# A change to a kernel

A Trainium2 kernel in raw Bass. Each change is traced through the code before it is run; then its result is given, and at the end why.

## The inputs

From the reference program:

~~~python
D_MODEL = 1024
BATCH = 1
SEQ = 256
DEPTH = 2
D_MIX = D_MODEL
CONV_CH = D_MIX // 2
SGU_CH = D_MIX - CONV_CH
CONV_GROUPS = 8
SGU_HEADS = 4
SGU_HEAD_DIM = SGU_CH // SGU_HEADS
CONV_WIDTH = 31
CHUNK = 128
D_IN = 2 * CONV_CH + 2 * SGU_CH
D_FF = 2816
N_EXPERTS = 8
TOP_K = 2
N_DENSE = (DEPTH + 1) // 2
N_MOE = DEPTH // 2
EPS = 1e-6
DEPTH_2 = 1
N_META = 16
BLOCK = 128
PAD = BLOCK - N_META
HEAD_DIM = 64
SB_HEADS = 8
SB_WIDTH = SB_HEADS * HEAD_DIM
SWA_Q_HEADS = 16
SWA_KV_HEADS = 2
SWA_GROUP = SWA_Q_HEADS // SWA_KV_HEADS
SWA_WIDTH = SWA_Q_HEADS * HEAD_DIM
SWA_KV_WIDTH = SWA_KV_HEADS * HEAD_DIM
WINDOW = 128
ROPE_THETA = 10000.0
RMS_EPS = 1e-6
SPLITS = (SB_WIDTH, SB_WIDTH, SB_WIDTH, SWA_WIDTH, SWA_KV_WIDTH, SWA_KV_WIDTH, SB_WIDTH, SWA_WIDTH, D_MODEL, D_MODEL)
IN_COLS = sum(SPLITS)
_drawn_inputs = setup_inputs
def setup_inputs(seed=0):
    out = dict(first_inputs(seed))
    for name, value in second_inputs(seed + 1).items():
        if name != "x":
            out[name + "_2"] = value
    return out
def setup_inputs(seed=0):
    import zlib
    import numpy as np
    out = dict(_drawn_inputs(seed))
    spreads = {}
    factors = {'conv_nb': 3.478,
     'sgu_nb': 3.863,
     'norm_gain_2': 7.977,
     'attn_sinks_2': 8.0,
     'final_norm_gain_2': 2.707}
    for name, (base, spread) in spreads.items():
        noise = np.random.default_rng([zlib.crc32(name.encode()), seed]).standard_normal(out[name].shape)
        drawn = base * np.exp(spread * noise) if base else spread * noise
        out[name] = __import__('jax').numpy.asarray(drawn.astype(out[name].dtype))
    for name, factor in factors.items():
        out[name] = (out[name] * factor).astype(out[name].dtype)
    return out
~~~

## The kernel

This version passes the check below. Parts that the changes do not touch are left out, as marked.

~~~python
import numpy as np
import concourse.bass as bass
from concourse import mybir
F32 = mybir.dt.float32
F32R = mybir.dt.float32r
BF16 = mybir.dt.bfloat16
I32 = mybir.dt.int32
ALU = mybir.AluOpType
ACT = mybir.ActivationFunctionType
AX = mybir.AxisListType
P = 128
T = 256
NB = T // P
D = 1024
KT = D // P
CC = 512
CT = CC // P
ZC = 4 * CC
TAPS = 31
SH = 4
FF = 2816
FT = FF // P
NE = 8
EPS = 1e-6
ITEMS = NE + (2 * T) // (P + 1)
NEG = -1e30
RAWS, SPLITS = 4, 3
RAWSB = 3
SLOT = 3072
MIX_CHUNKS = 12
FFN_CHUNKS = 24
TW = 352
HALF = FF // 2
HT = FT // 2
PIECES = ((0, 512), (512, 1024), (1024, HALF))
LAYER_CHUNKS = MIX_CHUNKS + FFN_CHUNKS
MOE0 = LAYER_CHUNKS + MIX_CHUNKS
SLOTB = 2560
BCH_IN, BCH_SB, BCH_SW, BCH_OUT = 20, 2, 4, 4
Q2W = 320
META = 16
HD = 64
SBH, SWH, KVH = 8, 16, 2
SBW = SBH * HD
SWW = SWH * HD
KVW = KVH * HD
O_SBQ, O_SBK, O_SBV, O_SWQ = 0, 512, 1024, 1536
O_SWK, O_SWV, O_SBZ, O_SWZ = 2560, 2688, 2816, 3328
O_GSB, O_GSW = 4352, 5376
IN2 = 6400
QKV = O_SBZ
def constants():
    i = np.arange(P)
    ident = np.eye(P)
    iota = np.tile(i[None, :], (P, 1))
    small = np.concatenate([ident, iota], 1)
    causal = (i[:, None] <= i[None, :]).astype(float)
    group = (i[:, None] // 64 == i[None, :] // 64) / 64.0
    centre = ident - group
    mean8 = np.zeros((P, CT, 8))
    spread8 = np.zeros((P, CT, P))
# ... lines 62 to 66 left out
    before = (i[:, None] < i[None, :]).astype(float)
    e = np.arange(NE)
    earlier = np.tile((e[None, :] < e[:, None]).astype(float).reshape(1, -1), (P, 1))
    route = np.concatenate([before, np.ones((P, P)), earlier, np.tile(e[None, :], (P, 1))], 1)
# ... lines 71 to 78 left out
    def angles(pos):
        a = pos.astype(np.float32)[:, None] * inv.astype(np.float32)[None, :]
        c, s = np.cos(a), np.sin(a)
        return np.concatenate([c, c], 1), np.concatenate([-s, s], 1)
# ... lines 83 to 89 left out
def model_program(nc, a, out):
    at = [((nc.sbuf_base + 63) // 64) * 64]
    size = {F32: 4, F32R: 4, I32: 4, BF16: 2}
    def nbytes(shape, dt):
        return (int(np.prod(shape[1:])) * size[dt] + 31) // 32 * 32
    def place(name, shape, dt, cursor=None):
        cur = at if cursor is None else cursor
        t = nc.alloc_sbuf_tensor_at(name, list(shape), dt, offset=cur[0])
        cur[0] += nbytes(shape, dt)
        return t
# ... lines 100 to 113 left out
    small = place("small", [P, 2 * P], F32)
    ident, iota = small[:, 0:P], small[:, P:2 * P]
    eps = place("eps", [P, 1], F32)
    sumsq = place("sumsq", [P, NB], F32)
# ... lines 118 to 162 left out
    eT_lo = place("eT_lo", [P, FT, P], F32R, cur)
    eh = place("eh", [P, FF], F32, cur)
    xn_hi = place("xn_hi", [P, NB, D], F32R, cur)
    xn_lo = place("xn_lo", [P, NB, D], F32R, cur)
# ... lines 167 to 177 left out
    xs = nc.dram_tensor("xs", ((ITEMS + 1) * P, D), F32, kind="Internal").ap()
    ys = nc.dram_tensor("ys", (ITEMS * P, D), F32, kind="Internal").ap()
# ... lines 180 to 182 left out
    before, ones = croute[:, 0:P], croute[:, P:2 * P]
# ... lines 184 to 202 left out
    which = place("which", [P, 3, NE], F32, cur)
# ... lines 204 to 260 left out
    ps = nc.alloc_psum_tensor("ps", [P, 8, 512], F32)
    TP = (4, 5)
    DOWN = (6, 7, 0, 1)
    def f(t):
        return t.bitcast(F32)
    def sem(name):
        return nc.alloc_semaphore(name)
    w_landed = [sem(f"w_landed{s}") for s in range(RAWS)]
    hi_made, lo_made, w_used = sem("hi_made"), sem("lo_made"), sem("w_used")
    wb_landed = [sem(f"wb_landed{s}") for s in range(RAWSB)]
    bhi_made, blo_made, bw_used = sem("bhi_made"), sem("blo_made"), sem("bw_used")
# ... lines 272 to 274 left out
    small_landed, gain_b_landed = sem("small_landed"), sem("gain_b_landed")
# ... lines 276 to 307 left out
    tp_filled, tp_hi, tp_freed = sem("tp_filled"), sem("tp_hi"), sem("tp_freed")
    esilu_made, emult_made = sem("esilu_made"), sem("emult_made")
    Z_ORDER = (1, 0, 3, 2)
    DVE_TILES = (0, 1, 3)
    PE_TILE = 2
    OUT_ROWS = (4, 6, 0, 2)
    def down_tiles(d):
        return range(3 * d, min(3 * d + 3, FT))
    def half_tiles(d):
        first = HT * (d // 4) + 3 * (d % 4)
        return range(first, min(first + 3, HT * (d // 4 + 1)))
    def words(c):
        if c >= MOE0:
            j = (c - MOE0) % FFN_CHUNKS
            return 2 * HALF if j < 16 else D * len(half_tiles(j - 16))
        j = c % LAYER_CHUNKS - MIX_CHUNKS
        if j < 0:
            return 2048
        return 8 * TW if j < 16 else D * len(down_tiles(j - 16))
    def mixer_source(l, j):
        if j < 8:
            q, kh = Z_ORDER[j // 2], j % 2
            return a["w_in"][l, kh * 512:kh * 512 + 512, q * CC:q * CC + CC].rearrange("(t p) n -> p t n", p=P)
        k = OUT_ROWS[j - 8]
        return a["w_out"][l, k * P:(k + 2) * P, :].rearrange("(t p) n -> p t n", p=P)
    def ffn_source(j):
        if j < 16:
            w = a["ffn_wg"] if j % 2 == 0 else a["ffn_wu"]
            q = j // 2
            return w[0, :, q * TW:q * TW + TW].rearrange("(t p) n -> p t n", p=P)
        t = down_tiles(j - 16)
        return a["ffn_wd"][0, t[0] * P:(t[-1] + 1) * P, :].rearrange("(t p) n -> p t n", p=P)
    wg_v = a["moe_wg"].rearrange("l e (t p) n -> (l e) p t n", p=P)
    wu_v = a["moe_wu"].rearrange("l e (t p) n -> (l e) p t n", p=P)
    wd_v = a["moe_wd"].rearrange("l e (t p) n -> (l e) p t n", p=P)
    def expert_source(e, j):
        if j < 16:
            g, k = j // 4, 2 * (j % 4)
            w = wg_v if g % 2 == 0 else wu_v
            first = HALF * (g // 2)
            return w[e, :, k:k + 2, first:first + HALF]
        t = half_tiles(j - 16)
        return wd_v[e, :, t[0]:t[-1] + 1, :]
    def chunk(i, j):
        return MOE0 + FFN_CHUNKS * i + j
    def slot_view(ring, s, rows, width, kt=None):
        return ring[:, s, 0:rows * width].rearrange("p (t n) -> p t n", t=rows)
    def load(sp, c, src):
        if c >= RAWS:
            sp.wait_ge(lo_made, c - RAWS + 1)
        rows, width = src.shape[1], src.shape[2]
        sp.dma_start(slot_view(raw, c % RAWS, rows, width), src).then_inc(w_landed[c % RAWS], 16)
    def load_item(sp, i, j, src):
        sp.wait_ge(lo_made, chunk(i, j - RAWS + 1))
        rows, width = src.shape[1], src.shape[2]
        sp.dma_start(slot_view(raw, j % RAWS, rows, width), src).then_inc(w_landed[j % RAWS], 16)
    def make_high(act, c):
        act.wait_ge(w_landed[c % RAWS], 16 * (c // RAWS + 1))
        if c >= SPLITS:
            act.wait_ge(w_used, c - SPLITS + 1)
        n = words(c)
        nc.scalar.activation(high[:, c % SPLITS, 0:n], raw[:, c % RAWS, 0:n], ACT.Copy).then_inc(hi_made, 1)
    def make_high_item(act, i, j):
        act.wait_ge(w_landed[j % RAWS], 16 * (MOE0 // RAWS + j // RAWS + 1) + i * (16 * FFN_CHUNKS // RAWS))
        act.wait_ge(w_used, chunk(i, j - SPLITS + 1))
        n = words(chunk(0, j))
        nc.scalar.activation(high[:, j % SPLITS, 0:n], raw[:, j % RAWS, 0:n], ACT.Copy).then_inc(hi_made, 1)
    def make_low(dve, c):
        dve.wait_ge(hi_made, c + 1)
        n = words(c)
        nc.vector.tensor_tensor(low[:, c % SPLITS, 0:n], raw[:, c % RAWS, 0:n], f(high[:, c % SPLITS, 0:n]),
                                ALU.subtract).then_inc(lo_made, 1)
    def make_low_item(dve, i, j):
        dve.wait_ge(hi_made, chunk(i, j + 1))
        n = words(chunk(0, j))
        nc.vector.tensor_tensor(low[:, j % SPLITS, 0:n], raw[:, j % RAWS, 0:n], f(high[:, j % SPLITS, 0:n]),
                                ALU.subtract).then_inc(lo_made, 1)
    def keep_warm(bank, count):
        for _ in range(count):
            nc.tensor.transpose(ps[:, bank, 0:P], ident, ident)
    def three(out, xh, xl, wh, wl, first, last):
        nc.tensor.matmul(out, xh, wh, start=first, stop=False)
        nc.tensor.matmul(out, xh, wl, start=False, stop=False)
        return nc.tensor.matmul(out, xl, wh, start=False, stop=last)
    def row_product(hT, lT, tiles, s, acc_of, blocks, first, last, rings=None, done=None):
        hr, lr = rings or (high, low)
        wh, wl = (slot_view(r, s, len(tiles), D) for r in (hr, lr))
        def products(n, t, b):
            for half in range(2):
                c = slice(half * 512, half * 512 + 512)
                mm = three(ps[:, acc_of(b, half), :], hT[:, t, b * P:b * P + P], lT[:, t, b * P:b * P + P],
                           wh[:, n, c], wl[:, n, c], first and n == 0, last and n == len(tiles) - 1)
            return mm
        if done is not None:
            for b in range(blocks):
                for n, t in enumerate(tiles):
                    mm = products(n, t, b)
                if b < blocks - 1:
                    mm.then_inc(done, 1)
            return mm
        for n, t in enumerate(tiles):
            for b in range(blocks):
                mm = products(n, t, b)
        return mm
    BATCHES = ((0, 4), (4, 8), (8, 11), (11, 15), (15, 19), (19, 22))
    BATCH_BANKS = (6, 7, 6, 0, 1, 0)
    FILLS = 8
    X_AFTER = {20: (0, 1), 21: (1, 0)}
    AFTER_T = {9: 0, 10: 1, 11: 2, 17: 3, 18: 4, 19: 5}
    def fill_no(i, pos):
        return FILLS * i + pos
    def batch_of(tile):
        return next(n for n, (lo, hi) in enumerate(BATCHES) if lo <= tile < hi)
    NORMS = 7
    xm_landed, meta_sum, meta_std, meta_made = sem("xm_landed"), sem("meta_sum"), sem("meta_std"), sem("meta_made")
    mt_zero, mt_filled, mt_hi_made, mt_lo_made = sem("mt_zero"), sem("mt_filled"), sem("mt_hi_made"), sem("mt_lo_made")
    masks_made = sem("masks_made")
    bz_read, meta_read = sem("bz_read"), sem("meta_read")
    rope_made, qk_filled, qk_made = sem("rope_made"), sem("qk_filled"), sem("qk_made")
    sbz_filled, sb_log_made, sb_m_made, sbs_filled, sb_w_made, sbo_filled, sbo_made = (
        sem("sbz_filled"), sem("sb_log_made"), sem("sb_m_made"), sem("sbs_filled"), sem("sb_w_made"),
        sem("sbo_filled"), sem("sbo_made"))
    sc_filled, max_made, prob_made, sink_made, den_made = (
        sem("sc_filled"), sem("max_made"), sem("prob_made"), sem("sink_made"), sem("den_made"))
    pt_filled, pt_act, pt_dve, pv_done, swo_made = (
        sem("pt_filled"), sem("pt_act"), sem("pt_dve"), sem("pv_done"), sem("swo_made"))
    block_ready, swz_made = sem("block_ready"), sem("swz_made")
    ot_filled, ot_hi, ot_lo = sem("ot_filled"), sem("ot_hi"), sem("ot_lo")
    merged_made, x2_made, out_written = sem("merged_made"), sem("x2_made"), sem("out_written")
    upto, minus_ones = csec[:, 0:P], csec[:, P:2 * P]
    ANG = 2 * P + P + 4 * P
    def angle(n, which):
        return csec[:, ANG + 2 * HD * n + HD * which:ANG + 2 * HD * n + HD * which + HD]
    def words_b(c):
        return KT * Q2W if c < BCH_IN else 2 * D
    META_TILES = {1: (192, 320, 0), 2: (0, 320, 128), 3: (0, 320, 448), 4: (0, 256, 768), 8: (0, 256, 1024)}
    META_ORDER = sorted(META_TILES)
    SBO, SWO = O_SBQ, O_SWQ
    def gate_pieces(q):
        out = []
        for func, start, width, target in ((ACT.Silu, O_SBZ, SBW, lambda b: z_sb[:, b, :]), (ACT.Silu, O_SWZ, SWW, lambda b: z_sw[:, b, :]),
                                           (ACT.Sigmoid, O_GSB, D, lambda b: gsig[:, 0, b, :]),
                                           (ACT.Sigmoid, O_GSB + D, D, lambda b: gsig[:, 1, b, :])):
            lo, hi = max(start, q * Q2W), min(start + width, (q + 1) * Q2W)
            if lo < hi:
                out.append((func, lo - q * Q2W, hi - q * Q2W, [target(b)[:, lo - start:hi - start] for b in range(NB)]))
        return out
    SW_FIRST = 13
    SB_BANKS = (2, 2, 0, 2)
    SB_META = (4, 4, 5, 4)
    def sw_place(n):
        return 2 * (n % 2) + n // 4, (n // 2 % 2) * T
    def merge_bank(b, half):
        return 2 + 2 * b + half
    def second_loads(sp, n_items):
        sp.wait_ge(w_used, chunk(n_items, 0) - 4)
        sp.dma_start(xm[:, :], a["meta_tokens_2"]).then_inc(xm_landed, 16)
        sp.dma_start(gain_b[:, :], a["norm_gain_2"][0:1, :].to_broadcast([P, D])).then_inc(gain_b_landed, 16)
        sp.wait_ge(lo_made, chunk(n_items, 0))
        for c in range(BCH_IN + BCH_SB + BCH_SW + BCH_OUT):
            if c >= RAWSB:
                sp.wait_ge(blo_made, c - RAWSB + 1)
            if c < BCH_IN:
                src = a["w_in_2"][0, :, c * Q2W:c * Q2W + Q2W].rearrange("(t p) n -> p t n", p=P)
            else:
                n = c - BCH_IN
                w, n = ((a["w_branch_sb_2"], n) if n < BCH_SB else (a["w_branch_swa_2"], n - BCH_SB)
                        if n < BCH_SB + BCH_SW else (a["w_out_2"], n - BCH_SB - BCH_SW))
                src = w[0, 2 * n * P:(2 * n + 2) * P, :].rearrange("(t p) n -> p t n", p=P)
            sp.dma_start(slot_view(rawb, c % RAWSB, src.shape[1], src.shape[2]), src).then_inc(wb_landed[c % RAWSB], 16)
        for b in range(NB):
            sp.wait_ge(xn_made, 2 * NORMS - 1 + b)
            sp.dma_start(out[0, b * P:b * P + P, :], xn[:, b, :]).then_inc(out_written, 16)
        sp.wait_ge(out_written, 32)
    def second_small_loads(pool):
        pool.memset(f(mT_hi[:, :, :]), 0.0).then_inc(mt_zero, 1)
        pool.memset(f(mT_lo[:, :, :]), 0.0).then_inc(mt_zero, 1)
        pool.wait_ge(region_free, 1)
        pool.memset(sbkTm[:, :, :, :], 0.0).then_inc(mt_zero, 1)
        pool.dma_start(csec[:, :], a["c_second"]).then_inc(second_landed, 16)
        pool.dma_start(sinks[:, :], a["attn_sinks_2"][0:1, :].to_broadcast([P, SWH])).then_inc(second_landed, 16)
        pool.wait_ge(second_landed, 32)
        pool.tensor_copy(sbm[:, :], csec[:, 2 * P:3 * P]).then_inc(masks_made, 1)
        pool.tensor_copy(swm[:, :, :], csec[:, 3 * P:7 * P].rearrange("p (b n) -> p b n", b=NB)).then_inc(masks_made, 1)
        pool.tensor_copy(identb[:, :], ident).then_inc(masks_made, 1)
    def second_scalar(act, n_items, prepare, norm_std, xt_high):
        steps = [0]
        def step(ins):
            steps[0] += 1
            ins.then_inc(act_steps, 1)
            act.wait_ge(act_steps, steps[0])
        made = [0]
        def high_upto(c):
            while made[0] <= min(c, 29):
                c1 = made[0]
                act.wait_ge(wb_landed[c1 % RAWSB], 16 * (c1 // RAWSB + 1))
                if c1 >= SPLITS:
                    act.wait_ge(bw_used, c1 - SPLITS + 1)
                n = words_b(c1)
                nc.scalar.activation(highb[:, c1 % SPLITS, 0:n], rawb[:, c1 % RAWSB, 0:n], ACT.Copy).then_inc(bhi_made, 1)
                made[0] += 1
# ... lines 509 to 535 left out
        def read_block(q, b, bank):
            for func, lo, hi, targets in gate_pieces(q):
                ins = nc.scalar.activation(targets[b], ps[:, bank, lo:hi], func)
            ins.then_inc(bz_read, 1)
        def read_tile(q):
            act.wait_ge(bw_used, q + 1)
            for b in range(NB):
                read_block(q, b, 2 * (q % 2) + b)
# ... lines 544 to 564 left out
        def sb_log(p):
            s, meta = SB_BANKS[p], SB_META[p]
            act.wait_ge(sbz_filled, p + 1)
            if p:
                act.wait_ge(sb_m_made, 2 * p)
            nc.scalar.activation(sb_a[:, :, :], ps[:, s:s + 2, 0:3 * P], ACT.Abs)
            step(nc.scalar.activation(sb_am[:, :], ps[0:META, meta, :], ACT.Abs))
            nc.scalar.activation(sb_a[:, :, :], sb_a[:, :, :], ACT.Exp, scale=-1.0)
            step(nc.scalar.activation(sb_am[:, :], sb_am[:, :], ACT.Exp, scale=-1.0))
            nc.scalar.activation(sb_a[:, :, :], sb_a[:, :, :], ACT.Ln, bias=one[:, 0:1]).then_inc(sb_log_made, 1)
            nc.scalar.activation(sb_am[:, :], sb_am[:, :], ACT.Ln, bias=one[0:META, 0:1]).then_inc(sb_log_made, 1)
        def sb_weights(p):
            s, meta = SB_BANKS[p], SB_META[p]
            act.wait_ge(sbs_filled, p + 1)
            if p:
                act.wait_ge(sbo_filled, p)
            nc.scalar.activation(sb_w[:, :, :], ps[:, s:s + 2, 0:3 * P], ACT.Exp).then_inc(sb_w_made, 1)
            nc.scalar.activation(sb_wm[:, :], ps[0:META, meta, :], ACT.Exp).then_inc(sb_w_made, 1)
# ... lines 583 to 641 left out
        norm_std(6, 1)
    def second_vector(dve, n_items, step, norm_sum, norm_apply, xt_low):
        made = [0]
        def low_upto(c):
            while made[0] <= min(c, 29):
                c1 = made[0]
                dve.wait_ge(bhi_made, c1 + 1)
                n = words_b(c1)
                nc.vector.tensor_tensor(lowb[:, c1 % SPLITS, 0:n], rawb[:, c1 % RAWSB, 0:n], f(highb[:, c1 % SPLITS, 0:n]),
                                        ALU.subtract).then_inc(blo_made, 1)
                made[0] += 1
# ... lines 653 to 670 left out
        for q in range(9):
            low_upto(q + 2)
            if q in META_TILES:
                lo, hi, to = META_TILES[q]
                k = META_ORDER.index(q)
                dve.wait_ge(bw_used, q + 1)
                nc.vector.tensor_copy(meta_kv[0:META, to:to + hi - lo], ps[0:META, 6 + k % 2, 0:hi - lo]).then_inc(meta_read, 1)
        dve.wait_ge(bz_read, 18)
        dve.wait_ge(second_landed, 32)
        half = HD // 2
        def rotate(rows, src, heads, n):
            s = src.rearrange("p (h d) -> p h d", h=heads)
            tmp = rtmp[0:rows, 0:heads * HD].rearrange("p (h d) -> p h d", h=heads)
            c, sn = (angle(n, k)[0:rows, :].rearrange("p (o d) -> p o d", o=1) for k in (0, 1))
            nc.vector.tensor_tensor(tmp[:, :, 0:half], s[:, :, half:HD], sn[:, :, 0:half].to_broadcast([rows, heads, half]), ALU.mult)
            step(nc.vector.tensor_tensor(tmp[:, :, half:HD], s[:, :, 0:half], sn[:, :, half:HD].to_broadcast([rows, heads, half]), ALU.mult))
            step(nc.vector.tensor_tensor(s, s, c.to_broadcast([rows, heads, HD]), ALU.mult))
            step(nc.vector.tensor_tensor(s, s, tmp, ALU.add))
# ... lines 689 to 699 left out
        def sb_m(p):
            s, meta = SB_BANKS[p], SB_META[p]
            if p:
                dve.wait_ge(sbs_filled, p)
            dve.wait_ge(sb_log_made, 2 * p + 2)
            nc.vector.scalar_tensor_tensor(sb_m_[:, :, :], ps[:, s:s + 2, 0:3 * P], 0.0, sb_a[:, :, :], ALU.max, ALU.add).then_inc(sb_m_made, 1)
            nc.vector.scalar_tensor_tensor(sb_mm[:, :], ps[0:META, meta, :], 0.0, sb_am[:, :], ALU.max, ALU.add).then_inc(sb_m_made, 1)
# ... lines 707 to 713 left out
        def sw_max(w):
            g = w % 2
            dve.wait_ge(sc_filled, w + 1)
            step(nc.vector.tensor_reduce(mx[:, :].rearrange("p (q r) -> p r q", r=2),
                                         ps[:, 0:4, :].rearrange("p (r a) (u n) -> p r (a u) n", r=2, u=2), AX.X, ALU.max))
            step(nc.vector.tensor_tensor(mx[:, :], mx[:, :], sinks[:, 8 * g:8 * g + 8], ALU.max))
            if w:
                dve.wait_ge(den_made, w)
            nc.vector.tensor_scalar(nmax[:, :], mx[:, :], -1.0, None, ALU.mult).then_inc(max_made, 1)
            nc.vector.tensor_tensor(esink[:, :], sinks[:, 8 * g:8 * g + 8], mx[:, :], ALU.subtract).then_inc(max_made, 1)
# ... lines 724 to 777 left out
        def add_last(b):
            for half_ in range(2):
                part = x[:, b, half_ * 512:half_ * 512 + 512]
                if b == 0:
                    dve.wait_ge(acc_ready, 4)
                else:
                    dve.wait_ge(bw_used, BCH_IN + BCH_SB + BCH_SW + BCH_OUT)
                nc.vector.tensor_tensor(part, part, ps[:, DOWN[2 * b + half_], :], ALU.add).then_inc(x2_made, 1)
# ... lines 786 to 790 left out
        norm_apply(6, xn, 1)
    def second_tensor(pe, n_items, norm_transposes):
        keep_warm(3, 16)
        pe.wait_ge(meta_made, 1)
# ... lines 795 to 802 left out
        def tile_block(q, b, bank, kts):
            wh, wl = (slot_view(r, q % SPLITS, KT, Q2W) for r in (highb, lowb))
            for k in kts:
                mm = three(ps[:, bank, 0:Q2W], xT_hi[:, k, b * P:b * P + P], xT_lo[:, k, b * P:b * P + P],
                           wh[:, k, :], wl[:, k, :], k == 0, k == KT - 1)
            return mm
# ... lines 809 to 822 left out
        def wait_read(q):
            pe.wait_ge(bz_read, 2 * q + 2)
# ... lines 825 to 937 left out
        def pt_fill(w, fl):
            k = 4 * w + fl
            if k >= 2:
                pe.wait_ge(pt_act if k % 2 == 0 else pt_dve, k // 2)
            else:
                pe.wait_ge(qk_made, 10)
            pe.wait_ge(prob_made, 8 * w + 2 * fl + 2)
            for n in range(2):
                for kb in range(2):
                    mm = nc.tensor.transpose(ps[:, TP[k % 2], (2 * n + kb) * P:(2 * n + kb + 1) * P],
                                             prob[:, 2 * fl + n, kb * P:kb * P + P], ident)
            mm.then_inc(pt_filled, 1)
# ... lines 950 to 970 left out
        def gate_block(w, b):
            if w < 3:
                q = SW_FIRST + w
                pe.wait_ge(blo_made, q + 1)
                if w == 0 and b == 0:
                    pe.wait_ge(sbo_made, 2)
                else:
                    pe.wait_ge(bz_read, 2 * q + b)
                tile_block(q, b, 7, range(KT)).then_inc(bw_used if b else block_ready, 1)
# ... lines 980 to 1009 left out
        pe.wait_ge(xt_lo, 24)
        def branch(c, tiles, hT, lT, acc, first, last):
            pe.wait_ge(blo_made, c + 1)
            out_last = c == BCH_IN + BCH_SB + BCH_SW + BCH_OUT - 1
            mm = row_product(hT, lT, tiles, c % SPLITS, acc, NB, first, last, (highb, lowb), acc_ready if out_last else None)
            mm.then_inc(bw_used, 1)
        def down_bank(b, half):
            return DOWN[2 * b + half]
# ... lines 1018 to 1029 left out
    def big_transposes(src):
        for b in range(NB):
            for m in range(2):
                for kk in range(4):
                    mm = nc.tensor.transpose(ps[:, 4 + 2 * b + m, kk * P:kk * P + P], src(b, 4 * m + kk), ident)
                mm.then_inc(xt_filled, 1)
    DENSE_AFTER = {2: (0,), 4: (1,), 6: (2, 3), 8: (4,), 10: (5,), 12: (6, 7), 14: (8,), 16: (9, 10)}
    def dense_free(q):
        return -(-(-(-TW * (q - 3) // P)) // 2)
    def dense_transposes(pe, j):
        for m in DENSE_AFTER.get(j, ()):
            pe.wait_ge(mult_made, 2 * (-(-(2 * m + 2) * P // TW)))
            if m >= 2:
                pe.wait_ge(ht_lo, m - 1)
            for kk in range(2):
                t = (2 * m + kk) % (4 * TW // P)
                for b in range(NB):
                    mm = nc.tensor.transpose(ps[:, TP[m % 2], (2 * kk + b) * P:(2 * kk + b + 1) * P],
                                             h[:, b, t * P:t * P + P], ident)
            mm.then_inc(ht_filled, 1)
    with nc.Block() as block:
# ... lines 1051 to 1070 left out
            def load_tokens(i):
                if isinstance(i, int):
                    sp.wait_ge(xs_landed, 16 * 2 * NB)
                    sp.wait_ge(g0_filled, 4)
                else:
                    sp.wait_ge(tp_filled, fill_no(i, 0))
                sp.dma_start(xg[:, :], xs_v[i + 1, :, :]).then_inc(xg_landed, 16)
# ... lines 1078 to 1098 left out
        def _(pool):
            def load_gain(n, src):
                pool.wait_ge(xn_made, 2 * n)
                pool.dma_start(gain[:, :], src.to_broadcast([P, D])).then_inc(gain_landed[1], 16)
            def load_mix(l):
                rows = rows16[:, :]
                pool.dma_start(cmix[:, :], a["c_mix"]).then_inc(mix_landed, 16)
                pool.dma_start(rows[0:4, :], a["sgu_b"][l]).then_inc(mix_landed, 16)
                for n, name in enumerate(("conv_b", "conv_ng", "conv_nb")):
                    pool.dma_start(rows[4 + 4 * n:8 + 4 * n, :], a[name][l].rearrange("(t p) -> t p", p=P)).then_inc(mix_landed, 16)
                pool.dma_start(conv_rows[:, :], a["conv_w"][l, :, 0, :]).then_inc(mix_landed, 16)
                pool.dma_start(sgu_rows[:, :, :], a["sgu_w"][l].rearrange("h t s -> t h s")).then_inc(mix_landed, 16)
                pool.dma_start(sgu_g[:, :], a["sgu_ng"][l:l + 1, :].to_broadcast([P, CC])).then_inc(mix_landed, 16)
                pool.dma_start(sgu_o[:, :], a["sgu_nb"][l:l + 1, :].to_broadcast([P, CC])).then_inc(mix_landed, 16)
            def diagonals(l):
                pool.wait_ge(prep_made, 2 * l + 2)
                for k in range(TAPS):
                    if k * P == NB * D:
                        pool.wait_ge(ct_filled, 2 * l + 2)
                    w = cols[:, 16 + TAPS * PE_TILE + k:17 + TAPS * PE_TILE + k]
                    ins = pool.tensor_scalar(diag[:, k, :], ident, w, None, ALU.mult)
                ins.then_inc(diag_made, 1)
            def sgu_gain(l):
                for b in range(NB):
                    pool.wait_ge(vnorm_made, NB * SH * l + SH * (b + 1))
                    pool.tensor_tensor(v[:, b, :], v[:, b, :], sgu_g[:, :], ALU.mult).then_inc(vg_made, 1)
                    pool.wait_ge(vg_made, NB * l + b + 1)
                    pool.tensor_tensor(v[:, b, :], v[:, b, :], sgu_o[:, :], ALU.add).then_inc(vn_made, 1)
# ... lines 1127 to 1150 left out
            for r, y in enumerate((y_first, y_second)):
                pool.wait_ge(eo_landed, 16 * (n_items + r))
                if r == 0:
                    pool.wait_ge(g0_filled, 4)
                else:
                    pool.wait_ge(tp_filled, fill_no(n_items, 0))
                pool.tensor_tensor(turn[:, r:r + 1], eps[:, :], eps[:, :], ALU.add).then_inc(pool_steps, 1)
                pool.wait_ge(pool_steps, r + 1)
# ... lines 1159 to 1164 left out
        def _(act):
            made = [0]
            tables = [0]
            def high_upto(c):
                while made[0] <= c:
                    make_high(act, made[0])
                    made[0] += 1
            def prepare(func):
                tables[0] += 1
                nc.scalar.activation(unused[:, tables[0] - 1:tables[0]], eps[:, :], func)
            def norm_std(n, b):
                if b == 0:
                    nc.scalar.activation(xn[:, 0, :], x[:, 0, :], ACT.Square, accum_out=sumsq[:, 0:1]).then_inc(sumsq_made[0], 1)
                act.wait_ge(sumsq_made[b], n + 1)
                nc.scalar.activation(std[:, b:b + 1], sumsq[:, b:b + 1], ACT.Sqrt, bias=eps[:, 0:1], scale=1.0 / D).then_inc(std_made, 1)
            def xt_high(tn, b):
                for m in range(2):
                    act.wait_ge(xt_filled, 4 * tn + 2 * b + m + 1)
                    nc.scalar.activation(xT_hi[:, 4 * m:4 * m + 4, b * P:b * P + P],
                                         ps[:, 4 + 2 * b + m, :].rearrange("p (t n) -> p t n", t=4), ACT.Copy).then_inc(xt_hi, 1)
            def norm(n, tn):
                norm_std(n, 0)
                xt_high(tn, 0)
                norm_std(n, 1)
                xt_high(tn, 1)
            def mixer(l):
                c0 = LAYER_CHUNKS * l
                high_upto(c0 + 3)
                for b in range(NB):
                    act.wait_ge(w_used, c0 + 2)
                    nc.scalar.activation(sig[:, b, :], ps[:, b, :], ACT.Sigmoid).then_inc(sig_made, 1)
                high_upto(c0 + 6)
# ... lines 1197 to 1201 left out
                for b in range(NB):
                    act.wait_ge(w_used, c0 + 6)
                    nc.scalar.activation(v[:, b, :], ps[:, b, :], ACT.Gelu).then_inc(v_made, 1)
                high_upto(c0 + 8)
# ... lines 1206 to 1214 left out
                for b in range(NB):
                    act.wait_ge(w_used, c0 + 8)
                    nc.scalar.activation(u[:, b, :], ps[:, 2 + b, :], ACT.Gelu).then_inc(u_made, 1)
                high_upto(c0 + 10)
# ... lines 1219 to 1256 left out
            def dense_silu(q):
                for b in range(NB):
                    act.wait_ge(w_used, MIX_CHUNKS + 2 * q + 1)
                    if q >= 4:
                        act.wait_ge(ht_filled, dense_free(q))
                    nc.scalar.activation(h[:, b, (q % 4) * TW:(q % 4) * TW + TW], ps[:, b, :][:, 0:TW], ACT.Silu).then_inc(silu_made, 1)
            def dense_hidden_high(m):
                act.wait_ge(ht_filled, m + 1)
                nc.scalar.activation(hT_hi[:, 2 * m:2 * m + 2, :], ps[:, TP[m % 2], :].rearrange("p (t n) -> p t n", t=2),
                                     ACT.Copy).then_inc(ht_hi, 1)
# ... lines 1267 to 1287 left out
            def item(i, mh):
# ... lines 1289 to 1294 left out
                for j in range(3, FFN_CHUNKS + 2):
# ... lines 1296 to 1298 left out
                    if c in (3, 11):
                        half = c // 8
                        act.wait_ge(w_used, chunk(i, c) + 1)
                        if first and half == 0:
                            act.wait_ge(routed, 1)
# ... lines 1304 to 1306 left out
                    if c in AFTER_T:
# ... lines 1308 to 1312 left out
                        nc.scalar.activation(eT_hi[:, lo:hi, :].rearrange("p t n -> p (t n)"),
                                             ps[:, BATCH_BANKS[n], 0:(hi - lo) * P], ACT.Copy).then_inc(tp_hi, 1)
                    if c in X_AFTER:
                        part, bank = X_AFTER[c]
                        act.wait_ge(tp_filled, fill_no(i, 6 + part) + 1)
                        nc.scalar.activation(xe_hi[:, part * 4 * P:(part + 1) * 4 * P], ps[:, bank, :], ACT.Copy).then_inc(tp_hi, 1)
            def finish(i, last=False):
                act.wait_ge(w_used, chunk(i, 0))
                act.wait_ge(eo_landed, 16 * i)
                if last:
                    for b in range(NB):
                        act.wait_ge(y_landed[0][b], 16)
                for half in range(2):
                    nc.scalar.activation(eo[:, half * 512:half * 512 + 512], ps[:, 6 + half, :], ACT.Copy).then_inc(eo_made, 1)
                act.wait_ge(eo_made, 2 * i)
                act.dma_start(ys_v[i - 1, :, :], eo[:, :]).then_inc(eo_landed, 16)
            def static_high(i, j):
                if chunk(0, j) >= made[0]:
                    high_upto(chunk(0, j))
            def high_item(i, j):
                make_high_item(act, i, j)
# ... lines 1334 to 1348 left out
        def _(dve):
            made = [0]
            steps = [0]
            def low_upto(c):
                while made[0] <= c:
                    make_low(dve, made[0])
                    made[0] += 1
            def step(ins):
                steps[0] += 1
                ins.then_inc(dve_steps, 1)
                dve.wait_ge(dve_steps, steps[0])
            def norm_sum(n):
                nc.vector.tensor_tensor_reduce(out=xn[:, 1, :], in0=x[:, 1, :], in1=x[:, 1, :], scale=1.0, scalar=0.0,
                                               op0=ALU.mult, op1=ALU.add, accum_out=sumsq[:, 1:2]).then_inc(sumsq_made[1], 1)
            def norm_apply(n, target, b):
                dve.wait_ge(std_made, 2 * n + b + 1)
                nc.vector.reciprocal(rstd[:, b:b + 1], std[:, b:b + 1]).then_inc(rstd_made, 1)
                dve.wait_ge(rstd_made, 2 * n + b + 1)
                if n == 5:
                    dve.wait_ge(gain_b_landed, 16)
                else:
                    dve.wait_ge(gain_landed[min(n, 1)], 16 * max(n - (n == 6), 1))
                nc.vector.scalar_tensor_tensor(target[:, b, :], x[:, b, :], rstd[:, b:b + 1], (gain_b if n == 5 else gain)[:, :], ALU.mult,
                                               ALU.mult).then_inc(xn_made, 1)
            def xt_low(tn, b):
                for m in range(2):
                    dve.wait_ge(xt_hi, 4 * tn + 2 * b + m + 1)
                    nc.vector.tensor_tensor(xT_lo[:, 4 * m:4 * m + 4, b * P:b * P + P],
                                            ps[:, 4 + 2 * b + m, :].rearrange("p (t n) -> p t n", t=4),
                                            f(xT_hi[:, 4 * m:4 * m + 4, b * P:b * P + P]), ALU.subtract).then_inc(xt_lo, 1)
            def add_output(n, b):
                for half in range(2):
                    part = x[:, b, half * 512:half * 512 + 512]
                    if b == 0:
                        dve.wait_ge(acc_ready, n + 1)
                    else:
                        dve.wait_ge(w_used, (MIX_CHUNKS, LAYER_CHUNKS, MOE0)[n])
                    nc.vector.tensor_tensor(part, part, ps[:, DOWN[2 * b + half], :], ALU.add).then_inc(x_made, 1)
            def add_and_norm(n):
                add_output(n, 0)
                norm_apply(n + 1, xn, 0)
                add_output(n, 1)
                dve.wait_ge(x_made, 4 * n + 4)
                norm_sum(n + 1)
                xt_low(n + 1, 0)
                norm_apply(n + 1, xn, 1)
                low_upto((MIX_CHUNKS, LAYER_CHUNKS, MOE0)[n] + 1)
                xt_low(n + 1, 1)
            def mixer(l):
# ... lines 1398 to 1405 left out
                for b in range(NB):
                    dve.wait_ge(w_used, c0 + 4)
                    dve.wait_ge(sig_made, 2 * l + b + 1)
                    nc.vector.tensor_tensor(c_tok[:, b, :], sig[:, b, :], ps[:, 2 + b, :], ALU.mult).then_inc(c_made, 1)
# ... lines 1410 to 1414 left out
                def conv(first_tap, last_tap):
                    for k in range(first_tap, last_tap):
                        for n, t in enumerate(DVE_TILES, base + len(DVE_TILES) * k):
                            w = cols[:, 16 + TAPS * t + k:17 + TAPS * t + k]
                            src = cT[:, t, k:k + T]
                            if k == 0:
                                dve.wait_ge(ct_made, 2 * l + t // 2 + 1)
                                ins = nc.vector.tensor_scalar(yT[:, t, :], src, w, cols[:, 4 + t:5 + t], ALU.mult, ALU.add)
                            else:
                                dve.wait_ge(conv_step, n - len(DVE_TILES) + 1)
                                ins = nc.vector.scalar_tensor_tensor(yT[:, t, :], src, w, yT[:, t, :], ALU.mult, ALU.add)
                            ins.then_inc(conv_step, 1)
# ... lines 1427 to 1489 left out
            for j in range(FFN_CHUNKS):
                low_upto(c0 + min(j + 2, FFN_CHUNKS + 1))
                if j < 16 and j % 2 == 1:
                    q = j // 2
                    for b in range(NB):
                        dve.wait_ge(w_used, MIX_CHUNKS + 2 * q + 2)
                        dve.wait_ge(silu_made, 2 * q + b + 1)
                        part = h[:, b, (q % 4) * TW:(q % 4) * TW + TW]
# ... lines 1498 to 1537 left out
            def item(i, ml):
# ... lines 1539 to 1542 left out
                for j in range(3, FFN_CHUNKS + 2):
# ... lines 1544 to 1546 left out
                    if c in (7, 15):
                        half = c // 8
                        dve.wait_ge(w_used, chunk(i, c) + 1)
                        for t, (lo, hi) in enumerate(PIECES):
                            dve.wait_ge(esilu_made, 6 * i + 3 * half + t + 1)
                            part = eh[:, half * HALF + lo:half * HALF + hi]
                            nc.vector.tensor_tensor(part, part, ps[:, 3 + t, 0:hi - lo], ALU.mult).then_inc(emult_made, 1)
                    if c in AFTER_T:
                        n = AFTER_T[c]
                        lo, hi = BATCHES[n]
                        dve.wait_ge(tp_hi, fill_no(i, n) + 1)
                        nc.vector.tensor_tensor(eT_lo[:, lo:hi, :].rearrange("p t n -> p (t n)"),
                                                ps[:, BATCH_BANKS[n], 0:(hi - lo) * P],
                                                f(eT_hi[:, lo:hi, :]).rearrange("p t n -> p (t n)"),
                                                ALU.subtract).then_inc(tp_freed, 1)
                    if c in X_AFTER:
# ... lines 1563 to 1566 left out
            def static_low(i, j):
                if chunk(0, j) >= made[0]:
                    low_upto(chunk(0, j))
            def low_item(i, j):
                make_low_item(dve, i, j)
# ... lines 1572 to 1576 left out
            def experts(row):
                return row.rearrange("p (o e) -> p o e", o=1).to_broadcast([P, NB, NE])
            def tokens(column):
                return column.rearrange("p (b o) -> p b o", o=1).to_broadcast([P, NB, NE])
# ... lines 1581 to 1610 left out
            dve.wait_ge(routed, 1)
            n_items = dve.value_load(plan[0:1, 3:4], min_val=NE - 1, max_val=ITEMS - 1) + 1
            with dve.Fori(NE, ITEMS) as i:
                with dve.If(i < n_items):
                    item(i, low_item)
            for r, y in enumerate((y_first, y_second)):
# ... lines 1617 to 1621 left out
            nc.vector.memset(one[:, :], 1.0).then_inc(region_free, 1)
            second_vector(dve, n_items, step, norm_sum, norm_apply, xt_low)
        @block.tensor
        def _(pe):
            def norm_transposes(n, tn, b):
                pe.wait_ge(xn_made, 2 * n + b + 1)
                for m in range(2):
                    for kk in range(4):
                        k = 4 * m + kk
                        mm = nc.tensor.transpose(ps[:, 4 + 2 * b + m, kk * P:kk * P + P], xn[:, b, k * P:k * P + P], ident)
                    mm.then_inc(xt_filled, 1)
            def first_products(n, product):
                if n:
                    keep_warm(3, 30)
                for b in range(NB):
                    norm_transposes(n, n, b)
                    pe.wait_ge(xt_lo, 4 * n + 2 * b + 2)
                    if b == 0 and n:
                        pe.wait_ge(x_made, 4 * n)
                    mm = product(b)
                return mm
            def token_transposes(src, banks, count):
                for m in range(2):
                    for kk in range(2):
                        for b in range(NB):
                            t = 2 * m + kk
                            mm = nc.tensor.transpose(ps[:, banks[m], (2 * kk + b) * P:(2 * kk + b + 1) * P],
                                                     src[:, b, t * P:t * P + P], ident)
                    mm.then_inc(count, 1)
            def mixer(l):
                c0 = LAYER_CHUNKS * l
                for j in range(8):
# ... lines 1654 to 1662 left out
                    def product(b):
                        pe.wait_ge(lo_made, c + 1)
                        for k in range(4):
                            kt = 4 * kh + k
                            mm = three(ps[:, 2 * (q % 2) + b, :], xT_hi[:, kt, b * P:b * P + P], xT_lo[:, kt, b * P:b * P + P],
                                       wh[:, k, :], wl[:, k, :], kt == 0, kt == KT - 1)
                        return mm
                    if j == 0:
                        mm = first_products(2 * l, product)
                    else:
                        for b in range(NB):
                            mm = product(b)
                    mm.then_inc(w_used, 1)
                    if j == 2:
                        pe.wait_ge(mix_landed, 16 * 9 * (l + 1))
                        nc.tensor.transpose(ps[:, 6, 0:16], rows16[:, :], ident[0:16, 0:16])
                        for t in range(CT):
                            mm = nc.tensor.transpose(ps[:, 6, 16 + TAPS * t:16 + TAPS * (t + 1)], conv_rows[:, t * P:t * P + P],
                                                     ident[0:TAPS, 0:TAPS])
                        mm.then_inc(prep_filled, 1)
                        for hh in range(SH):
                            mm = nc.tensor.transpose(ps[:, 7, hh * P:hh * P + P], sgu_rows[:, hh, :], ident)
                        mm.then_inc(prep_filled, 1)
                    if j == 4:
# ... lines 1687 to 1692 left out
                def conv(first_tap, last_tap):
                    for k in range(first_tap, last_tap):
                        mm = nc.tensor.matmul(ps[:, 6, 0:T], diag[:, k, :], cT[:, PE_TILE, k:k + T], start=(k == 0),
                                              stop=(k == TAPS - 1))
                    return mm
# ... lines 1698 to 1707 left out
                def out_chunk(n):
                    c = c0 + 8 + n
                    pe.wait_ge(lo_made, c + 1)
                    k = OUT_ROWS[n]
                    mm = row_product(xT_hi, xT_lo, (k, k + 1), c % SPLITS, lambda b, half: DOWN[2 * b + half], NB,
                                     n == 0, n == 3, done=acc_ready if n == 3 else None)
                    mm.then_inc(w_used, 1)
                keep_warm(3, 22)
                pe.wait_ge(cat_lo, 4 * l + 2)
# ... lines 1717 to 1719 left out
                keep_warm(3, 24)
                pe.wait_ge(conv_step, len(DVE_TILES) * TAPS * (l + 1))
                for m in range(2):
                    for kk in range(2):
# ... lines 1724 to 1743 left out
            for j in range(16):
# ... lines 1745 to 1751 left out
                def product(b):
                    pe.wait_ge(lo_made, c + 1)
                    for k in range(KT):
                        mm = three(ps[:, 2 * up + b, 0:TW], xT_hi[:, k, b * P:b * P + P], xT_lo[:, k, b * P:b * P + P],
                                   wh[:, k, :], wl[:, k, :], k == 0, k == KT - 1)
                    return mm
                if j == 0:
                    mm = first_products(1, product)
                else:
                    for b in range(NB):
                        mm = product(b)
                mm.then_inc(w_used, 1)
                dense_transposes(pe, j)
            for d in range(8):
# ... lines 1766 to 1771 left out
                mm = row_product(hT_hi, hT_lo, tiles, c % SPLITS, lambda b, half: DOWN[2 * b + half], NB, d == 0,
                                 d == 7, done=acc_ready if d == 7 else None)
                mm.then_inc(w_used, 1)
                dense_transposes(pe, 16 + d)
            mixer(1)
            pe.wait_ge(router_lo_made, 1)
            def router_product(b):
                for k in range(KT):
                    mm = three(ps[:, 0, b * NE:b * NE + NE], xT_hi[:, k, b * P:b * P + P], xT_lo[:, k, b * P:b * P + P],
                               router_hi[:, k, :], router_lo[:, k, :], k == 0, k == KT - 1)
                return mm
# ... lines 1783 to 1792 left out
            def gather(p):
                if p >= 2:
                    pe.wait_ge(g0_freed, p - 1)
                for part, base in ((xn_hi, 0), (xn_lo, 2 * P)):
                    for kk in range(2):
                        k = 2 * p + kk
                        for b in range(NB):
                            mm = nc.tensor.matmul(ps[:, TP[p % 2], base + kk * P:base + kk * P + P],
                                                  part[:, b, k * P:k * P + P], pick[:, b, :], start=(b == 0), stop=(b == 1))
                mm.then_inc(g0_filled, 1)
            def token_tiles(i, part, bank):
                pe.wait_ge(xg_landed, 16 * (i + 1))
                pe.wait_ge(tp_freed, fill_no(i, 5 + part))
                for kk in range(4):
                    k = 4 * part + kk
                    mm = nc.tensor.transpose(ps[:, bank, kk * P:kk * P + P], xg[:, k * P:k * P + P], ident)
                mm.then_inc(tp_filled, 1)
            def item(i):
                first = isinstance(i, int)
                for j in range(16):
                    g, up, half = j // 4, j // 4 % 2, j // 8
                    pe.wait_ge(lo_made, chunk(i, j) + 1)
                    if j == 0:
                        if first:
                            pe.wait_ge(g0_freed, 4)
                        else:
                            pe.wait_ge(tp_freed, fill_no(i, 0))
                    if j == 4 and not first:
                        pe.wait_ge(emult_made, 6 * i)
                    if j == 8:
                        pe.wait_ge(esilu_made, 6 * i + 3)
                    if j == 12:
                        pe.wait_ge(emult_made, 6 * i + 3)
                    wh, wl = (slot_view(r, j % SPLITS, 2, HALF) for r in (high, low))
                    for k in range(2):
                        kt = 2 * (j % 4) + k
                        for t, (lo, hi) in enumerate(PIECES):
                            mm = three(ps[:, 3 * up + t, 0:hi - lo], xe_hi[:, kt * P:kt * P + P], xe_lo[:, kt * P:kt * P + P],
                                       wh[:, k, lo:hi], wl[:, k, lo:hi], kt == 0, kt == KT - 1)
                    mm.then_inc(w_used, 1)
                    hidden_transposes(i, j)
                for d in range(8):
                    j = 16 + d
                    tiles = half_tiles(d)
                    pe.wait_ge(lo_made, chunk(i, j) + 1)
                    pe.wait_ge(tp_freed, fill_no(i, max(batch_of(tiles[-1]), 2)) + 1)
                    row_product(eT_hi, eT_lo, tiles, j % SPLITS, lambda b, half: 6 + half, 1, d == 0,
                                d == 7).then_inc(w_used, 1)
                    hidden_transposes(i, j)
                    if j in X_AFTER:
                        token_tiles(i, *X_AFTER[j])
            def hidden_transposes(i, j):
                if j in AFTER_T:
                    n = AFTER_T[j]
                    lo, hi = BATCHES[n]
                    pe.wait_ge(emult_made, 6 * i + n + 1)
                    if n < 2 and not isinstance(i, int):
                        pe.wait_ge(eo_made, 2 * i)
                    if n in (2, 5):
                        pe.wait_ge(tp_freed, fill_no(i, n) - 1)
                    for t in range(lo, hi):
                        mm = nc.tensor.transpose(ps[:, BATCH_BANKS[n], (t - lo) * P:(t - lo + 1) * P], eh[:, t * P:t * P + P], ident)
                    mm.then_inc(tp_filled, 1)
            pe.wait_ge(pick_made, 2)
            for p in range(4):
                gather(p)
            item(0)
            with pe.Fori(1, NE) as i:
                item(i)
            pe.wait_ge(routed, 1)
            n_items = pe.value_load(plan[0:1, 3:4], min_val=NE - 1, max_val=ITEMS - 1) + 1
            with pe.Fori(NE, ITEMS) as i:
                with pe.If(i < n_items):
                    item(i)
            second_tensor(pe, n_items, norm_transposes)
_INS = ["x", "norm_mix", "w_in", "conv_w", "conv_b", "conv_ng", "conv_nb", "sgu_ng", "sgu_nb", "sgu_w", "sgu_b", "w_out",
        "norm_ffn", "ffn_wg", "ffn_wu", "ffn_wd", "moe_router", "moe_wg", "moe_wu", "moe_wd", "norm_final",
        "meta_tokens_2", "norm_gain_2", "w_in_2", "w_branch_sb_2", "w_branch_swa_2", "w_out_2", "attn_sinks_2",
        "final_norm_gain_2"]
def kernel(**inputs):
    import concourse.bacc as bacc
    from concourse.bass_utils import run_bass_kernel_spmd
    nc = bacc.Bacc("TRN2", target_bir_lowering=False, num_devices=1)
    arrays, given = {}, {}
    named = {name: np.ascontiguousarray(inputs[name]) for name in _INS}
    named.update(constants())
    for name, value in named.items():
        arrays[f"in_{name}"] = value
        given[name] = nc.dram_tensor(f"in_{name}", value.shape, mybir.dt.from_np(value.dtype), kind="ExternalInput").ap()
    out = nc.dram_tensor("out_x", (1, T, D), F32, kind="ExternalOutput").ap()
    model_program(nc, given, out)
    r = run_bass_kernel_spmd(nc, [arrays], core_ids=[0])
    return r.results[0]["out_x"]
~~~

## The check

Each version is built for the chip and then run in the instruction-level simulator with its race detector on. The run must end, and the outputs must be finite and agree with the reference within bounds. A version can fail by a data race, a semaphore race, a deadlock, NaN or inf, wrong values, a read of memory that it has not written, or a refusal by the build. The simulator fills memory that was never written with NaN and refuses most reads of bytes that still belong to an earlier tile.

## Change 1, to the kernel above

~~~diff
--- before.py
+++ after.py
@@ -339,7 +339,7 @@
         return a["ffn_wd"][0, t[0] * P:(t[-1] + 1) * P, :].rearrange("(t p) n -> p t n", p=P)
     wg_v = a["moe_wg"].rearrange("l e (t p) n -> (l e) p t n", p=P)
     wu_v = a["moe_wu"].rearrange("l e (t p) n -> (l e) p t n", p=P)
-    wd_v = a["moe_wd"].rearrange("l e (t p) n -> (l e) p t n", p=P)
+    wd_v = a["moe_wd"].rearrange("l e (h p t) n -> (l e) p h t n", h=2, p=P)
     def expert_source(e, j):
         if j < 16:
             g, k = j // 4, 2 * (j % 4)
@@ -347,7 +347,8 @@
             first = HALF * (g // 2)
             return w[e, :, k:k + 2, first:first + HALF]
         t = half_tiles(j - 16)
-        return wd_v[e, :, t[0]:t[-1] + 1, :]
+        first = t[0] % HT
+        return wd_v[e, :, t[0] // HT, first:first + len(t), :]
     def chunk(i, j):
         return MOE0 + FFN_CHUNKS * i + j
     def slot_view(ring, s, rows, width, kt=None):
@@ -416,6 +417,7 @@
     AFTER_T = {9: 0, 10: 1, 11: 2, 17: 3, 18: 4, 19: 5}
     def fill_no(i, pos):
         return FILLS * i + pos
+    eh_rows = eh[:, :].rearrange("q (h p t) -> q h t p", h=2, t=HT)
     def batch_of(tile):
         return next(n for n, (lo, hi) in enumerate(BATCHES) if lo <= tile < hi)
     NORMS = 7
@@ -460,7 +462,7 @@
     def merge_bank(b, half):
         return 2 + 2 * b + half
     def second_loads(sp, n_items):
-        sp.wait_ge(w_used, chunk(n_items, 0) - 4)
+        sp.wait_ge(w_used, chunk(n_items, 0) - 3)
         sp.dma_start(xm[:, :], a["meta_tokens_2"]).then_inc(xm_landed, 16)
         sp.dma_start(gain_b[:, :], a["norm_gain_2"][0:1, :].to_broadcast([P, D])).then_inc(gain_b_landed, 16)
         sp.wait_ge(lo_made, chunk(n_items, 0))
@@ -1845,13 +1847,13 @@
                 if j in AFTER_T:
                     n = AFTER_T[j]
                     lo, hi = BATCHES[n]
-                    pe.wait_ge(emult_made, 6 * i + n + 1)
+                    pe.wait_ge(emult_made, 6 * i + 3 * (n // 3 + 1))
                     if n < 2 and not isinstance(i, int):
                         pe.wait_ge(eo_made, 2 * i)
                     if n in (2, 5):
                         pe.wait_ge(tp_freed, fill_no(i, n) - 1)
                     for t in range(lo, hi):
-                        mm = nc.tensor.transpose(ps[:, BATCH_BANKS[n], (t - lo) * P:(t - lo + 1) * P], eh[:, t * P:t * P + P], ident)
+                        mm = nc.tensor.transpose(ps[:, BATCH_BANKS[n], (t - lo) * P:(t - lo + 1) * P], eh_rows[:, t // HT, t % HT, :], ident)
                     mm.then_inc(tp_filled, 1)
             pe.wait_ge(pick_made, 2)
             for p in range(4):
~~~

### Trace

1. The diff, hunk by hunk.
 - `wd_v` splits the 2816 rows of `moe_wd` as `(h p t)` and gains a dimension `h`.
 - `expert_source` for j >= 16 indexes `h`, then a range of t. The chunks go to the `raw` slots.
 - `eh_rows` is a new strided view of `eh`.
 - `second_loads` waits for `w_used` at `chunk(n_items, 0) - 3` instead of -4, before loading `xm` and `gain_b`.
 - `hidden_transposes` changes its `emult_made` threshold and reads `eh_rows`. The banks remain 6, 7, 6, 0, 1, 0.

2. Shapes of the weight view. 2816 = 2 * 128 * 11, so t = 11 = HT, and row = 1408h + 11p + t. For d = 0, tiles 0..2 give h 0, t 0:3. For d = 3, tiles 9, 10 give h 0, t 9:11. For d = 4, tiles 11..13 give h 1, t 0:3. For d = 7, tiles 20, 21 give h 1, t 9:11. The integer index drops `h`, leaving [128, len, 1024], so `src.shape[1]` and `src.shape[2]` still mean rows and width. Words are 3072 or 2048, equal to `words`, and fit `SLOT`. Each partition's source is 12288 or 8192 contiguous bytes on the DRAM side, and partitions stay in dim 0 of the SBUF side.

3. Do hidden values meet the same rows? `eh_rows[:, t // HT, t % HT, :]` picks columns 1408h + 11p + t, p = 0..127. Tile 0 is 0, 11, ..., 1397. Tile 10 is 10, ..., 1407. Tile 11 starts at 1408. Tile 21 ends at 1408 + 1397 + 10 = 2815, the last column. After the transpose, partition p of `eT_hi[:, t, :]` holds hidden unit 1408h + 11p + t, and `row_product` multiplies it with `wh[:, n, c]`, whose partition p is that same row. The sum over hidden units is permuted only, so values agree up to rounding order.

4. Is the strided operand legal? It is fp32 SBUF, 128 partitions through dim 0, one free step of 11 elements, 4-byte aligned. The Trainium skill's SBUF page gives operands a 16-bit element step, so 11 fits. The output is still a contiguous 128-column fp32 piece inside one bank. `p` is inferred as 128 in the rearrange, and `eh` is placed before this line.

5. Are the inputs of each tile complete? A strided tile spans all three `PIECES` of its half. The DVE gives three `emult_made` increments at c = 7 and three at c = 15. The new threshold is 6i + 3 for n = 0, 1, 2 and 6i + 6 for n = 3, 4, 5. Batches 0..2 cover tiles 0..10 and batches 3..5 cover 11..21, so none crosses a half. For i = 0: 3, 3, 3, 6, 6, 6; for i = 7: 45 and 48. These cover every byte read.

6. Can the stronger wait deadlock? Batch 0 comes after j = 9. The multiplies of half 0 need `w_used` for chunk 7 and `esilu_made` 6i + 3, whose producer starts at c = 3 with `w_used` for chunk 3. Neither needs a transpose of j = 9, and the DVE's own batch read at c = 9 follows its c = 7 work. The PE already needed 6i + 3 before j = 12. Batch 3 is after j = 17; its six multiplies need chunk 15, already issued. The omitted start of each loop trip is not needed to find a new cycle from these lines, though it cannot be read in full.

7. Is `eh` overwritten too early? Half 0 of the next item is written after `w_used` of its chunk 3, half 1 after chunk 11. Both follow all six transpose batches of the previous item in the PE's stream, and the skill's TensorE page states that matmuls complete in program order. The strided read stays inside its half, so half 1's writes cannot touch batches 0..2.

8. The final loads. The places of `xm` and `gain_b` are not printed. Could they lie over `eh`? The old threshold is met by j = 19's product, issued before batch 5's transposes. Those now read across the whole of half 1, not only its last tiles. The new threshold needs j = 20's product, which is issued after batch 5, so all `eh` transposes have finished. The wait is only later, and the PE reaches j = 20 using chunks whose loads precede this point, since the following `lo_made` wait presumes all of them. `y_second` waits for `tp_filled` at 8 * n_items, again past batch 5; the memsets of `mT_hi` come after that in the pool's stream.

9. Other tenants of the late item: `y_first` waits on `g0_filled` only, which suits the gather's sources rather than `eh`; its placement is left out. The slot reuse counts and bank waits are untouched.

10. Weighing: no fault follows from the printed lines. The riskiest access is batch 5's strided read of half 1 beside the `xm` and `gain_b` loads, closed by the `- 3`. The second is batch 0's read of the whole half, closed by `6 * i + 3 * (n // 3 + 1)`. The forecast is a pass, with the omitted placements as the remaining doubt.

Verdict before the run: it passes the check (chance of passing: 90 in 100).

### Result

The version passed the check. It also gave the right result on a Trainium2 chip.

## Why change 1 passed

A near version failed with a data race:

~~~text
RaceCondition: Single-core race (core 0)
WRITE(gain_b_166) without proper synchronization with prior op READ(eh_98) which is PE instruction #5747, but this WRITE is only synchronized with PE instructions through #5746. The current op is SDMA packets on HWDGE queue of SP (qSPDynamicHW) engines 0,1,2,3,4,5,6,7,8,9,10,11,12,13,14,15 (#276 on engine 0).
Prior Instruction I-7364 :  PE Matmult wait:S[tp_freed]>=R[PE_tmp_7361] out=[dt.float32@ps_set:[[4096, 128], [1, 128]]] in=[dt.float32@small_59_set:[[256, 128], [1, 128]], dt.float32@eh_98_set+1416:[[2816, 128], [11, 128]]] start_tensor_calc=True stop_tensor_calc=True is_transpose=True tile_size=(128, 128) tile_position=(0, 0) 
[cut]
~~~

From that version to this one:

~~~diff
--- before.py
+++ after.py
@@ -463,5 +463,5 @@
         return 2 + 2 * b + half
     def second_loads(sp, n_items):
-        sp.wait_ge(w_used, chunk(n_items, 0) - 4)
+        sp.wait_ge(w_used, chunk(n_items, 0) - 3)
         sp.dma_start(xm[:, :], a["meta_tokens_2"]).then_inc(xm_landed, 16)
         sp.dma_start(gain_b[:, :], a["norm_gain_2"][0:1, :].to_broadcast([P, D])).then_inc(gain_b_landed, 16)
~~~

The easiest place to break is batch 5 of the last item, beside the late loads of `xm` and `gain_b`. `eh_rows[:, t // HT, t % HT, :]` makes each transpose read across its half with a step of 11, so tiles 19, 20 and 21 reach across columns 1416 to 2815. In the original kernel those tiles read only columns 2432 to 2815.

With `- 4`, `w_used` is met by the product of j = 19. `hidden_transposes` runs after that increment, so batch 5 is not covered. The near version's message shows this: its prior read is at `eh_98_set+1416`, which is 1408 + 8, tile 19, with step 11. It is PE #5747, while the write of `gain_b` is ordered only through #5746. That `gain_b` overlaps `eh` comes from the message, as its placement is not printed. That the original was protected because its batch 5 columns missed those bytes is likely.

With `- 3` the count needs the product of j = 20, issued after batch 5. The Trainium skill's TensorE page states that matmuls complete in program order, so the increment covers the transposes.

The values hold because `wd_v` and `eh_rows` both map tile and partition to row 1408h + 11p + t, and `6 * i + 3 * (n // 3 + 1)` waits for all three pieces of every half read.

The trace in hindsight. The forecast was right. Step 8 decided it, with step 3 for the values and step 5 for the producer wait. Step 9 is false where it says "`y_first` waits on `g0_filled` only": the code first has `pool.wait_ge(eo_landed, 16 * (n_items + r))`, which for r = 0 is 16 * n_items. Step 8 also guesses that the memsets of `mT_hi` come later in the pool's stream; the call is in left-out lines. Its question whether `xm` or `gain_b` lies over `eh` is answered for `gain_b` by the near version's message; for `xm` no message shows it. Step 6 partly rests on left-out loop lines, and the passing run settles its deadlock doubt for the simulated input.

To carry over. When a read is changed from contiguous tiles to a strided view, each tile touches the whole span, so recheck both the wait for its producers and every later write over that span, counting whether the semaphore's increment is issued before or after the widened read.
